# A change to a kernel

A Trainium2 kernel in raw Bass. Each change is traced through the code before it is run; then its result is given, and at the end why.

## The inputs

From the reference program:

~~~python
D_MODEL = 2048
BATCH = 1
SEQ = 256
DEPTH = 2
DEC_BATCH = 8
DEC_SEQ = 1
PAST_LEN = 1024
PAGE_SIZE = 128
N_A = DEPTH // 2
N_B = DEPTH - N_A
D_RNN = D_MODEL
N_RNN_HEADS = 8
RNN_BLOCK = D_RNN // N_RNN_HEADS
RG_CONV = 4
RG_C = 8.0
N_HEADS = 16
Q_LORA = 512
KV_LORA = 512
NOPE_DIM = 128
ROPE_DIM = 64
V_DIM = 128
ROPE_THETA = 10000.0
ATTN_SCALE = 1.0 / math.sqrt(NOPE_DIM + ROPE_DIM)
Q_BLOCK = 128
D_FF = 3 * D_MODEL
FFN_CONV = 3
EPS = 1e-6
kernel_name = "yoco_rglru_mla_convffn_step"
~~~

The reference program's inputs, by name, type and shape:

~~~text
x_prompt: float32 [1, 256, 2048]
x_sample: float32 [8, 1, 2048]
state_rglru_h: float32 [1, 8, 2048]
state_rglru_conv: float32 [1, 8, 3, 2048]
state_ffn_conv: float32 [2, 8, 2, 6144]
cache_kv_latent: float32 [80, 128, 512]
cache_k_rope: float32 [80, 128, 64]
page_table: int32 [8, 8]
norm_g: float32 [2, 4, 2048]
w_rg_in: float32 [1, 2048, 4096]
conv_rg_w: float32 [1, 4, 2048]
conv_rg_b: float32 [1, 2048]
w_rg_a: float32 [1, 8, 256, 256]
b_rg_a: float32 [1, 2048]
w_rg_i: float32 [1, 8, 256, 256]
b_rg_i: float32 [1, 2048]
rg_lambda: float32 [1, 2048]
w_rg_o: float32 [1, 2048, 2048]
kv_in_g: float32 [2048]
w_dkv: float32 [2048, 576]
kv_norm_g: float32 [512]
w_uk: float32 [512, 16, 128]
w_uv: float32 [512, 16, 128]
w_dq: float32 [1, 2048, 512]
q_norm_g: float32 [1, 512]
w_uq: float32 [1, 512, 16, 192]
w_mla_o: float32 [1, 2048, 2048]
w_ffn_g: float32 [2, 2048, 6144]
w_ffn_u: float32 [2, 2048, 6144]
ffn_conv_w: float32 [2, 3, 6144]
ffn_conv_b: float32 [2, 6144]
w_ffn_d: float32 [2, 6144, 2048]
~~~

## The kernel

This version passes the check below. Parts that the changes do not touch are left out, as marked.

~~~python
from contextlib import ExitStack
import concourse.bass as bass
from concourse import mybir
F32 = mybir.dt.float32
F32R = mybir.dt.float32r
I32 = mybir.dt.int32
ALU = mybir.AluOpType
ACT = mybir.ActivationFunctionType
AX = mybir.AxisListType
ds = bass.ds
P = 128
D = 2048
KT = D // P
S = 256
NB = 8
T = S + NB
FF = 3 * D
FT = FF // P
SECTIONS = FF // D
H = 16
NOPE, ROPE, LORA = 128, 64, 512
LT = LORA // P
PAGES, PAGE = 8, 128
PHYS = (NB * PAGES * 5) // 4
KEYS = PAGES * PAGE + NB
ATTN_SCALE = 1.0 / float(NOPE + ROPE) ** 0.5
EPS = 1e-6
RG_C = 8.0
LG = 8
RAW, SPLIT = 8, 4
FFN_CHUNKS = SECTIONS * (64 + 32)
FFN_PAIRS = SECTIONS * (16 + 8)
C_RGX = 0
C_RGY = C_RGX + 32
C_RGO = C_RGY + 32
C_FFN0 = C_RGO + 32
C_DKV = C_FFN0 + FFN_CHUNKS
C_DQ = C_DKV + 12
C_UQ = C_DQ + 8
C_UK = C_UQ + 12
C_UV = C_UK + 8
C_MO = C_UV + 8
C_FFN1 = C_MO + 32
C_END = C_FFN1 + FFN_CHUNKS
G_RGX = 0
G_RGY = G_RGX + 8
G_RGO = G_RGY + 8
G_FFN0 = G_RGO + 8
G_DKV = G_FFN0 + FFN_PAIRS
G_DQ = G_DKV + 3
G_UQ = G_DQ + 2
G_UK = G_UQ + 12
G_UV = G_UK + 8
G_MO = G_UV + 8
G_FFN1 = G_MO + 8
G_END = G_FFN1 + FFN_PAIRS
RG_ROWS = 3 * NB + 4 + 1
GATE_ROWS = 3 + NB
FF_ROWS = 2 * NB + 3 + 1
PT_RG = 0
PT_GATE = PT_RG + RG_ROWS * KT
PT_FF = PT_GATE + GATE_ROWS * KT
PT_NORM = PT_FF + 2 * FF_ROWS * FT
PT_KVIN = PT_NORM + 8 * KT
PT_KVN = PT_KVIN + KT
PT_QN = PT_KVN + LT
PT_END = PT_QN + LT
PT_TILES = -(-PT_END // P)
K_ID = 0
K_COS = K_ID + P
K_SIN = K_COS + T
K_MASK = K_SIN + T
K_OWN = K_MASK + P
K_SWAP = K_OWN + NB * NB
K_END = K_SWAP + P
# ... lines 76 to 80 left out
PAR_STEPS = 19
SQ_STEPS = 1 + 2 * (KT // 2 - 2)
N_X0, N_RGO, N_X1, N_F0, N_X2, N_C, N_CQ, N_MO, N_X3, N_F1 = range(10)
def parts(c):
    if C_DKV + 8 <= c < C_DQ:
        return 2
    if C_UQ <= c < C_UK:
        return 4 if (c - C_UQ) % 3 == 2 else 2
    return 1
def parts_before(c):
    return sum(parts(d) - 1 for d in range(C_DKV, min(c + 1, C_UK)) if d % RAW == c % RAW)
def loaded(c):
    return 16 * (c // RAW + 1 + parts_before(c))
class Semaphores:
    pass
def build(nc, I, O):
    with ExitStack() as ctx:
        def sem(name):
            return ctx.enter_context(nc.semaphore(name))
        at = [16512]
        def sb(name, shape, dt, offset=None):
            size = 4
            for n in shape[1:]:
                size *= n
            if offset is None:
                offset = at[0]
                at[0] += -(-size // 32) * 32
            assert offset + size <= 229344, (name, offset + size)
            return nc.alloc_sbuf_tensor_at(name, list(shape), dt, offset=offset)
# ... lines 110 to 114 left out
        PT = sb("PT", [P, PT_END], F32)
# ... lines 116 to 164 left out
        cT = sb("cT", [P, LT, T], F32, free_at)
# ... lines 166 to 176 left out
        qn = sb("qn", [P, H, T], F32, xn_at)
        qr = sb("qr", [P, H // 2, T], F32, xnl_at)
        mid_at = xnl_at + 4 * TILE2
        ukTh = sb("ukTh", [P, 4, LORA], F32R, h_at + 16 * LORA * 2)
        ukTl = sb("ukTl", [P, 4, LORA], F32R, h_at + 24 * LORA * 2)
        qsh = sb("qsh", [P, H, NB], F32R, mid_at + 2048)
# ... lines 183 to 185 left out
        qlat = sb("qlat", [P, LT, NB, H], F32, mid_at)
# ... lines 187 to 207 left out
        acc = [ctx.enter_context(nc.psum_tensor(f"acc{n}", [P, 512], F32)) for n in range(4)]
        mis = [ctx.enter_context(nc.psum_tensor(f"mis{n}", [P, 512], F32)) for n in range(4)]
        pT_ps, o_ps = (mis[2], acc[1]), (acc[3], mis[3])
        ident = kc[:, K_ID:K_ID + P]
# ... lines 212 to 215 left out
        def gain(l, n, j):
            c = PT_NORM + (l * 4 + n) * KT + j
            return PT[:, c:c + 1]
        def pcol(base, j):
            return PT[:, base + j:base + j + 1]
# ... lines 221 to 223 left out
        s.chunk_used = sem("chunk_used")
        s.acc_read = sem("acc_read")
# ... lines 226 to 266 left out
        s.q_step = sem("q_step")
        s.uk_turned = sem("uk_turned")
        s.uk_hi = sem("uk_hi")
        s.uk_read = sem("uk_read")
        s.qs_hi = sem("qs_hi")
        s.qs_ready = sem("qs_ready")
        s.ql_done = sem("ql_done")
        s.ql_ready = sem("ql_ready")
        s.sh_done = sem("sh_done")
        s.sh_ready = sem("sh_ready")
        s.cn_turned = sem("cn_turned")
        s.cn_ready = sem("cn_ready")
# ... lines 279 to 304 left out
        s.out_rows = sem("out_rows")
# ... lines 306 to 312 left out
        def out_plan_mid():
            for g in range(KT // 4):
                yield [rg_tail[:, 4 * g + k, :] for k in range(4)], 3 + NB, [
                    (O["p_rgc"][0, 0, :, 512 * g:512 * g + 512], 0, 3),
                    (O["s_rgc"][0, :, 2, 512 * g:512 * g + 512], 3, NB)]
            for g in range(KT // 4):
                yield [h_tail[:, 4 * g + k, :] for k in range(4)], 1 + NB, [
                    (O["p_h"][0, :, 512 * g:512 * g + 512], 0, 1),
                    (O["s_h"][0, :, 512 * g:512 * g + 512], 1, NB)]
            yield from out_plan_ff(0)
        def out_plan_ff(l):
            for g in range(FT // 4):
                yield [ff_tail[:, 4 * g + k, :] for k in range(4)], 2 + NB, [
                    (O["p_ffc"][l, 0, :, 512 * g:512 * g + 512], 0, 2),
                    (O["s_ffc"][l, :, 1, 512 * g:512 * g + 512], 2, NB)]
        def out_plan_c():
            for t in range(2):
                yield [cT[:, k, t * P:(t + 1) * P] for k in range(LT)], P, [
                    (O["p_kv"][0, t * P:(t + 1) * P, :], 0, P)]
            yield [cT[:, k, S:T] for k in range(LT)], NB, [(O["s_kv"][:, 0, :], 0, NB)]
            for t in range(2):
                yield [krT[0:ROPE, t * P:(t + 1) * P]], P, [(O["p_kr"][0, t * P:(t + 1) * P, :], 0, P)]
            yield [krT[0:ROPE, S:T]], NB, [(O["s_kr"][:, 0, :], 0, NB)]
        def out_plan_y():
            for g in range(KT // 4):
                for t in range(2):
                    yield [x[:, 4 * g + k, t * P:(t + 1) * P] for k in range(4)], P, [
                        (O["y_p"][0, t * P:(t + 1) * P, 512 * g:512 * g + 512], 0, P)]
                yield [x[:, 4 * g + k, S:T] for k in range(4)], NB, [
                    (O["y_s"][:, 0, 512 * g:512 * g + 512], 0, NB)]
        mid = list(out_plan_mid()) + list(out_plan_c())
        end = list(out_plan_ff(1)) + list(out_plan_y())
        plan = mid + end
        def sent(n):
            first = 0 if n < len(mid) else len(mid)
            sems = s.end_sent if first else s.mid_sent
            k = (n - first) % 4
            return sems[k], sum(16 * len(plan[m][2]) for m in range(first + k, n + 1, 4))
        def row_slot(n):
            return rows[:, n % 4, :] if n < len(mid) else yrows[:, (n - len(mid)) % 4, :]
        def row_width(tiles):
            return sum(t.shape[0] for t in tiles)
        def send(engine, n):
            engine.wait_ge(s.out_rows, n + 1)
            for dst, r, m in plan[n][2]:
                engine.dma_start(dst, row_slot(n)[r:r + m, 0:row_width(plan[n][0])]).then_inc(sent(n)[0], 16)
        def row_bank(n):
            return mis[n % 2] if n < len(mid) else mis[(n - len(mid)) % 3]
# ... lines 361 to 382 left out
        for base, src in row_plan:
# ... lines 384 to 391 left out
            def chunk(c, src, dst=None, off=0, part=0):
                if part == 0 and c >= RAW:
                    sp.wait_ge(s.lo_ready, off + (c - RAW + 1))
                if part == 0 and C_UK <= c - RAW < C_UV:
                    sp.wait_ge(s.chunk_used, off + (c - RAW + 1))
                dst = raw[:, c % RAW, :, :] if dst is None else dst
                sp.dma_start(dst, src).then_inc(s.raw_loaded[c % RAW], 16)
            def rows4(w, q, col, n=256):
                return w[512 * q:512 * q + 512, ds(col, n)].rearrange("(k p) n -> p k n", p=P)
            def stream(w, c0, col0, pairs):
                with sp.Fori(0, pairs // 2) as i:
                    for a in range(2):
                        for q in range(4):
                            chunk(c0 + 4 * a + q, rows4(w, q, i * 512 + (col0 + 256 * a)), off=i * 8)
# ... lines 406 to 461 left out
            def half(i, n, first):
                if not first:
                    sp.wait_ge(s.s_out, i * 2 + (n // 2 - 1))
                for g in range(4):
                    page = sp.value_load(ptab[0:1, ds(i * 16 + (4 * n + g), 1)], min_val=0, max_val=PHYS - 1)
                    sp.dma_start(cpage[:, n, g, :], ccache[ds(page, 1), :, :].rearrange("a k c -> k (a c)"))\
                        .then_inc(s.page_in[n], 16)
                    sp.dma_start(kpage[:, n, g, :], kcache[ds(page, 1), :, :].rearrange("a k c -> k (a c)"))\
                        .then_inc(s.page_in[n], 16)
# ... lines 471 to 486 left out
        MID_BEFORE, MID_STALL = 4, 6
        def mid_with(e):
            rest = len(mid) - MID_STALL
            return range(MID_STALL + rest * e // 12, MID_STALL + rest * (e + 1) // 12)
        @block.gpsimd
        def _(pool):
            for q, t, src in row_pieces[0::4]:
                pool.dma_start(ptrows[q:q + src.shape[0], t, :], src).then_inc(s.rows_in[1], 16)
            pool.dma_start(O["s_rgc"][0, :, 0:2, :], I["state_rglru_conv"][0, :, 1:3, :]).then_inc(s.shifted, 16)
            pool.dma_start(O["s_ffc"][:, :, 0, :].rearrange("l b f -> (l b) f"),
                           I["state_ffn_conv"][:, :, 1, :].rearrange("l b f -> (l b) f")).then_inc(s.shifted, 16)
            def columns(dst, base, nrows, tiles, first):
                src = PT[:, base:base + nrows * tiles].rearrange("p (r j) -> p r j", j=tiles)
                return pool.tensor_copy(dst, src[:, :, ds(first, 2)])
            def gate_weights(i, a):
                for e, w in enumerate((I["w_rg_a"], I["w_rg_i"])):
                    src = w[0, ds(i * 2 + a, 1), :, :].rearrange("h (k p) n -> p (h k) n", p=P)
                    pool.dma_start(gw[:, a, 2 * e:2 * e + 2, :], src).then_inc(s.gw_loaded[a], 16)
            def gate_columns(i, a):
                columns(gp[:, a, :, :], PT_GATE, GATE_ROWS, KT, i * 4 + 2 * a).then_inc(s.gate_par, 1)
# ... lines 507 to 526 left out
            with pool.Fori(0, 8) as i:
                columns(cwr[:, :, :], PT_RG, RG_ROWS, KT, i * 2).then_inc(s.cw_ready, 1)
                pool.wait_ge(s.acc_read, i * 2 + 2)
                pool.tensor_copy(rg_tail[:, ds(i * 2, 2), :], gs[:, :, S - 3:T]).then_inc(s.tail_saved, 1)
                pool.wait_ge(s.conv_step, i * 14 + 14)
# ... lines 532 to 537 left out
            def squares(b, g0):
                done = SQ_STEPS * b
                for j in range(KT // 2 - 1):
                    pool.wait_ge(s.acc_read, 2 * (g0 + j + 1))
                    tiles = f[:, 2 * j:2 * j + 2, :]
                    if j == 0:
# ... lines 544 to 554 left out
            def ffn(l, cs0, cw0):
                with pool.Fori(0, SECTIONS) as sec:
                    with pool.Fori(0, 8) as i:
                        pool.wait_ge(s.conv_step, sec * 80 + i * 10 + cs0)
                        columns(cwf[:, :, :], PT_FF + l * FF_ROWS * FT, FF_ROWS, FT, sec * 16 + i * 2)\
                            .then_inc(s.cw_ready, 1)
                        g = G_FFN0 if l == 0 else G_FFN1
                        pool.wait_ge(s.acc_read, sec * 48 + i * 4 + (2 * g + 2))
                        pool.tensor_copy(ff_tail[:, ds(sec * 16 + i * 2, 2), :], gs[:, :, S - 2:T])\
                            .then_inc(s.tail_saved, 1)
# ... lines 565 to 573 left out
            squares(3, G_END - KT // 2)
            pool.wait_ge(s.shifted, 32)
        def split_width(c):
            return P if C_DKV + 8 <= c < C_DQ else 256
        @block.scalar
        def _(act):
            def split(c, off=0):
                act.wait_ge(s.raw_loaded[c % RAW], (off * 2) + loaded(c))
                if c >= SPLIT:
                    act.wait_ge(s.chunk_used, off + (c - SPLIT + 1))
                n = split_width(c)
                act.activation(hi[:, c % SPLIT, :, 0:n], raw[:, c % RAW, :, 0:n], ACT.Copy).then_inc(s.hi_ready, 1)
            def high_pair(src, done, tile):
                for m in range(2):
                    act.wait_ge(s.h_full, done + (m + 1))
                    act.activation(hh[:, ds(tile + m, 1), :], src[:, m:m + 1, :], ACT.Copy).then_inc(s.h_hi, 1)
            def norm(src, sq_to, tiles):
                act.activation(sq_to[:, 0:tiles, :], src[:, 0:tiles, :], ACT.Square).then_inc(s.sq_done, 1)
            def root(n, features):
                act.wait_ge(s.stat_ready, n + 1)
                if n:
                    act.wait_ge(s.rstd_ready, n)
                act.activation(rms[:, :], mis[3][:, 0:T], ACT.Sqrt, scale=1.0 / features, bias=eps[:, 0:1])\
                    .then_inc(s.rms_ready, 1)
            def scaled(dst, base, xt):
                for j in range(KT):
                    act.wait_ge(s.x_tile, xt + j + 1)
                    act.activation(dst[:, j, :], x[:, j, :], ACT.Copy, scale=PT[:, base + j:base + j + 1])\
                        .then_inc(s.xn_hi, 1)
# ... lines 603 to 618 left out
            for n in range(6):
                act.wait_ge(s.turned, n + 1)
                w = min(512, PT_END - 512 * n)
                act.activation(PT[:, 512 * n:512 * n + w], mis[n % 4][:, 0:w], ACT.Copy).then_inc(s.pt_ready, 1)
            act.wait_ge(s.pt_ready, 6)
            for c in range(4):
# ... lines 625 to 652 left out
            def gate_root(i, b):
                act.wait_ge(s.gate_th, i * 4 + (2 * b + 2))
                if b:
                    act.wait_ge(s.gate_step, i * 16 + 8 * b)
                act.activation(sq[:, :, :], ta_of[b % 2][:, :, :], ACT.Sqrt).then_inc(s.gate_root, 1)
            def gelu_pair(i, a, gates_follow=True, root_follows=True):
                if root_follows:
                    gate_root(i, a + 1)
                if gates_follow:
                    gate_tanhs(i, a + 2)
                for c in range(4):
                    split(C_RGY + 4 + 4 * a + c, off=i * 8)
                for m in range(2):
                    act.wait_ge(s.acc_read, i * 4 + (2 * a + 2 * G_RGY + m + 1))
                    act.activation(ge[:, m, :], gs[:, m, :], ACT.Gelu_apprx_tanh).then_inc(s.gelu_done, 1)
                high_pair(ge, i * 4 + 2 * a, i * 4 + 2 * a)
                act.wait_ge(s.h_ready, i * 4 + (2 * a + 2))
# ... lines 670 to 680 left out
            def block_norm(b, n_f, acc_done, rows_first=()):
                act.wait_ge(s.acc_read, acc_done)
                norm(f[:, KT - 2:KT, :], sq_last, 2)
                for n in rows_first:
                    rows_out(n)
                root(n_f, D)
            def section(l, c0, h0, sec):
                def pair(i, lead=True):
                    if lead:
                        for c in range(4):
                            split(c0 + 4 + c, off=i * 8)
                    act.wait_ge(s.conv_step, i * 10 + (80 * sec + (CS_FFN0, CS_FFN1)[l] + 10))
                    for m in range(2):
                        act.activation(ge[:, m, :], cv[:, m, :], ACT.Gelu_apprx_tanh).then_inc(s.gelu_done, 1)
                    for c in range(4):
                        split(c0 + 8 + c, off=i * 8)
                    high_pair(us, i * 2 + (16 * sec + h0), i * 2)
                if sec == 0:
                    pair(0, lead=False)
                with act.Fori(1 if sec == 0 else 0, 8) as i:
                    pair(i)
                last = sec == SECTIONS - 1 and l == 1
                with act.Fori(0, 3 if last else 4) as i:
                    for c in range(8):
                        split(c0 + 68 + c, off=i * 8)
# ... lines 706 to 708 left out
            def ffn(l, c0, h0):
                for sec in range(SECTIONS):
                    section(l, c0 + 96 * sec, h0, sec)
# ... lines 712 to 717 left out
            scaled(hh, PT_NORM + 4 * KT, 32)
            root(N_X2, D)
            for c in range(C_DKV + 8, C_DKV + 16):
                split(c)
            act.wait_ge(s.acc_read, 2 * G_DKV + 4)
            norm(pre, sqs, LT)
            for c in range(C_DQ + 4, C_DQ + 8):
                split(c)
            root(N_C, LORA)
            for c in range(C_DQ + 8, C_DQ + 12):
                split(c)
                if c == C_DQ + 9:
                    act.wait_ge(s.c_step, LT)
                    act.activation(cTh[:, :, :], cT[:, :, :], ACT.Copy).then_inc(s.c_hi, 1)
            def rows_out(n):
                act.wait_ge(s.out_turned, n + 1)
                if 4 <= n < len(mid) or n >= len(mid) + 4:
                    act.wait_ge(*sent(n - 4))
                tiles, m, _ = plan[n]
                w = row_width(tiles)
                act.activation(row_slot(n)[0:m, 0:w], row_bank(n)[0:m, 0:w], ACT.Copy).then_inc(s.out_rows, 1)
            for n in range(2):
                rows_out(n)
            act.wait_ge(s.acc_read, 2 * G_UQ)
            norm(preq, sqs, LT)
            for n in range(2, MID_BEFORE):
                rows_out(n)
            root(N_CQ, LORA)
            for n in range(MID_BEFORE, MID_STALL):
                rows_out(n)
            act.wait_ge(s.c_step, 2 * LT)
            act.activation(cqh[:, :, :], preq[:, :, :], ACT.Copy).then_inc(s.c_hi, 1)
            for e in range(12):
                split(C_UQ + 4 + e)
                for n in mid_with(e):
                    rows_out(n)
            act.wait_ge(s.cn_turned, 1)
            act.activation(cnew[:, :], mis[0][0:NB, :], ACT.Copy).then_inc(s.cn_ready, 1)
            act.wait_ge(s.sh_done, 1)
            shifted = mis[1][0:ROPE, 0:NB * H // 2].rearrange("p (g b) -> p b g", b=NB)
            heads = qrs[:, :, :].rearrange("p b (g e) -> p b g e", e=2)
            act.activation(heads[:, :, :, 1], shifted, ACT.Copy).then_inc(s.sh_ready, 1)
            act.activation(heads[:, :, :, 0], qr[0:ROPE, :, S:T].rearrange("p g b -> p b g"), ACT.Copy)\
                .then_inc(s.sh_ready, 1)
            act.activation(qsh[:, :, :], qn[:, :, S:T], ACT.Copy).then_inc(s.qs_hi, 1)
            def latent_queries(u):
                for m in range(2):
                    h = 2 * u + m
                    act.wait_ge(s.ql_done, h + 1)
                    src = mis[2 + m][:, 0:LT * NB].rearrange("p (c b) -> p c b", b=NB)
                    act.activation(qlat[:, :, :, h], src, ACT.Copy).then_inc(s.ql_ready, 1)
            for u in range(8):
                split(C_UK + 4 + u)
                for m in range(2):
                    h = 2 * u + m
                    act.wait_ge(s.uk_turned, h + 1)
                    if u >= 2:
                        act.wait_ge(s.ql_done, h - 3)
                    act.activation(ukTh[:, h % 4, :], mis[m][:, :], ACT.Copy).then_inc(s.uk_hi, 1)
                if u:
                    latent_queries(u - 1)
            latent_queries(7)
            act.wait_ge(s.ql_ready, H)
            act.wait_ge(s.sh_ready, 2)
            def sample_step(i, b, pages, post):
                if pages:
                    if b:
                        act.wait_ge(s.s_scored, i * 2 + b)
                    act.activation(qb[:, :, :], qlat[:, :, ds(i * 2 + b, 1), :].rearrange("p c a h -> p c (a h)"),
                                   ACT.Copy).then_inc(s.qb_ready, 1)
                    act.activation(qrb[:, :], qrs[:, ds(i * 2 + b, 1), :].rearrange("p a h -> p (a h)"),
                                   ACT.Copy).then_inc(s.qb_ready, 1)
                for g in range(PAGES):
                    if pages:
                        act.wait_ge(s.pg_turned, i * 16 + (8 * b + g + 1))
                        act.activation(ctp[:, g % 2, :, :].rearrange("p c k -> p (c k)"), acc[g % 2][:, :],
                                       ACT.Copy).then_inc(s.pg_c, 1)
                    if post and g == 1:
                        act.wait_ge(s.s_step, i * 12 + (6 * b - 1))
                        act.activation(sp_[:, :], sp_[:, :], ACT.Exp, scale=ATTN_SCALE, bias=stats[0:H, 1:2],
                                       accum_out=stats[0:H, 2:3]).then_inc(s.s_exp, 1)
                    if post and g == 3:
                        act.wait_ge(s.s_turned, i * 2 + b)
                        act.activation(spT[:, 0:PAGES, :].rearrange("p g h -> p (g h)"), mis[2][:, 0:PAGES * H],
                                       ACT.Copy).then_inc(s.s_pT, 1)
                        act.activation(spT[0:NB, PAGES, :], mis[2][0:NB, PAGES * H:(PAGES + 1) * H],
                                       ACT.Copy).then_inc(s.s_pT, 1)
            sample_step(0, 0, True, False)
            with act.Fori(0, NB // 2 - 1) as i:
                sample_step(i, 1, True, True)
                sample_step(i, 2, True, True)
            sample_step(0, NB - 1, True, True)
            sample_step(0, NB, False, True)
            def exps(h):
                k = h % 2
                act.wait_ge(s.sm_step, 6 * h + 5)
                act.activation(sm[:, k, 0:P], sm[:, k, 0:P], ACT.Exp, scale=ATTN_SCALE,
                               bias=stats[:, 8 * k + 2:8 * k + 3],
                               accum_out=stats[:, 8 * k + 4:8 * k + 5]).then_inc(s.sm_exp, 1)
                act.activation(sm[:, k, P:3 * P], sm[:, k, P:3 * P], ACT.Exp, scale=ATTN_SCALE,
                               bias=stats[:, 8 * k + 3:8 * k + 4],
                               accum_out=stats[:, 8 * k + 5:8 * k + 6]).then_inc(s.sm_exp, 1)
            act.wait_ge(s.ol_ready, NB)
            act.activation(olh[:, :, :, :], olat[:, :, :, :], ACT.Copy).then_inc(s.ol_hi, 1)
            def heads_out(h):
                act.wait_ge(s.o_ps, h + 1)
                act.activation(hh[:, h, :], o_ps[h % 2][:, 0:T], ACT.Copy).then_inc(s.o_hi, 1)
                if h % 2:
                    split(C_UV + 4 + h // 2)
            exps(0)
            for h in range(H):
# ... lines 829 to 833 left out
                if h >= 2:
                    act.wait_ge(s.o_ps, h - 1)
                act.activation(pTs[:, h % 2, :], pT_ps[h % 2][:, 0:3 * P], ACT.Copy).then_inc(s.pT_ready, 1)
            heads_out(H - 1)
            with act.Fori(0, 4) as i:
# ... lines 839 to 848 left out
        def _(dve):
            def split(c, off=0):
                dve.wait_ge(s.hi_ready, off + (c + 1))
                n = split_width(c)
                dve.tensor_tensor(lo[:, c % SPLIT, :, 0:n], raw[:, c % RAW, :, 0:n],
                                  hi[:, c % SPLIT, :, 0:n].bitcast(F32), ALU.subtract).then_inc(s.lo_ready, 1)
            par = [0]
            def par_op(ins):
                par[0] += 1
                ins.then_inc(s.par_step, 1)
                dve.wait_ge(s.par_step, par[0])
            def row_sums(sq_from):
                dve.tensor_reduce(ssum[:, :], sq_from.rearrange("p j t -> p t j"), AX.X, ALU.add)\
                    .then_inc(s.sum_ready, 1)
            def inverse(n, out):
                dve.wait_ge(s.rms_ready, n + 1)
                dve.reciprocal(out[:, :], rms[:, :]).then_inc(s.rstd_ready, 1)
                dve.wait_ge(s.rstd_ready, n + 1)
            def mean_square(n, sq_from, out):
                dve.wait_ge(s.sq_done, n + 1)
                row_sums(sq_from)
                inverse(n, out)
            def low(dst, dst_hi, base, j, n):
                dve.wait_ge(s.xn_hi, n + j + 1)
                dve.scalar_tensor_tensor(out=dst[:, j, :], in0=x[:, j, :], scalar=PT[:, base + j:base + j + 1],
                                         in1=dst_hi[:, j, :].bitcast(F32), op0=ALU.mult, op1=ALU.subtract)\
                    .then_inc(s.xn_ready, 1)
            def evac(ins):
                ins.then_inc(s.acc_read, 1)
            def low_pair(src, done, tile):
                for m in range(2):
                    dve.wait_ge(s.h_hi, done + (m + 1))
                    dve.tensor_tensor(hl[:, ds(tile + m, 1), :], src[:, m:m + 1, :],
                                      hh[:, ds(tile + m, 1), :].bitcast(F32), ALU.subtract).then_inc(s.h_ready, 1)
# ... lines 883 to 914 left out
            def ramp_low(n, base, j, xn0, c0):
                low(xnl, xnh, base, j, xn0)
                if j == 11:
                    split(c0 + 4)
                if j == 15:
                    split(c0 + 5)
                if j == KT - 1:
                    split(c0 + 6)
                    dve.wait_ge(s.sq_done, n + 1)
                    row_sums((sq_h if n == N_X0 else f)[:, :, :])
                    split(c0 + 7)
# ... lines 926 to 928 left out
            def conv_pairs(i, leads=(0, 1)):
                for a in range(2):
# ... lines 931 to 936 left out
                    dve.wait_ge(s.cw_ready, i * 2 + (a + 1))
                    dve.wait_ge(s.acc_read, i * 4 + (2 * a + 2))
                    def f_tile(m, u, v, i=i, a=a):
                        return f[:, ds(i * 4 + (2 * a + m), 1), u:v].rearrange("p a t -> p (a t)")
# ... lines 941 to 970 left out
                def step(ins):
                    ins.then_inc(s.gate_step, 1)
# ... lines 973 to 1011 left out
            def project(c0, g0):
                with dve.Fori(0, 4) as i:
                    for a in range(2):
                        for c in range(4):
                            split(c0 + 4 + 4 * a + c, off=i * 8)
                        dve.wait_ge(s.chunk_used, i * 8 + (c0 + 4 * a + 4))
                        for m in range(2):
                            evac(dve.tensor_copy(f[:, ds(i * 4 + (2 * a + m), 1), :].rearrange("p a t -> p (a t)"),
                                                 acc[(2 * (g0 + a) + m) % 4][:, 0:T]))
            def last_add(j):
                dve.wait_ge(s.fnorm, 16 * 3 + j + 1)
                dve.tensor_tensor(x[:, j, :], x[:, j, :], f[:, j, :], ALU.add).then_inc(s.x_odd, 1)
# ... lines 1024 to 1045 left out
            def section(l, c0, g0, h0, sec):
                acc_g, acc_u = 2 * (g0 % 2), 2 * ((g0 + 1) % 2)
                def pair(i, lead=True):
# ... lines 1049 to 1056 left out
                    dve.wait_ge(s.cw_ready, i + (8 * sec + (9, 33)[l]))
                    dve.wait_ge(s.acc_read, i * 4 + (2 * g0 + 2))
                    conv_pair(gs, lambda m, u, v: cv[:, m, u:v], 3, cwf, i * 10 + (80 * sec + (CS_FFN0, CS_FFN1)[l]))
                    for c in range(4):
# ... lines 1061 to 1064 left out
                    for m in range(2):
                        dve.wait_ge(s.gelu_done, i * 2 + (16 * sec + h0 + m + 1))
                        dve.wait_ge(s.acc_read, i * 4 + (2 * g0 + 3 + m))
                        dve.tensor_tensor(us[:, m, :], us[:, m, :], ge[:, m, :], ALU.mult).then_inc(s.h_full, 1)
                    low_pair(us, i * 2 + (16 * sec + h0), i * 2)
# ... lines 1070 to 1091 left out
            def ffn(l, c0, g0, h0):
                for sec in range(SECTIONS):
                    section(l, c0 + 96 * sec, g0 + 24 * sec, h0, sec)
            project(C_RGO, G_RGO)
            dve.wait_ge(s.acc_read, 2 * G_FFN0)
            block_norm(0, PT_NORM + KT, N_RGO,
                       lambda j: ramp_low(N_X1, PT_NORM + 2 * KT, j, XN_1, C_FFN0))
            inverse(N_X1, rx)
            ffn(0, C_FFN0, G_FFN0, H_FFN0)
            dve.wait_ge(s.acc_read, 2 * G_DKV)
            block_norm(1, PT_NORM + 3 * KT, N_F0,
                       lambda j: ramp_low(N_X2, PT_KVIN, j, XN_KV, C_DKV))
# ... lines 1104 to 1106 left out
            def copies(g, dst, c_last, scale=True):
                dve.wait_ge(s.chunk_used, c_last + 1)
                for m in range(2):
                    src = acc[2 * (g % 2) + m][:, 0:T]
                    if scale:
                        evac(dve.tensor_tensor(dst(m), src, rx[:, :], ALU.mult))
                    else:
                        evac(dve.tensor_copy(dst(m), src))
# ... lines 1115 to 1121 left out
            g = G_DKV + 2
            dve.tensor_tensor(prk[:, :], acc[2 * (g % 2)][:, 0:T], rx[:, :], ALU.mult).then_inc(s.acc_read, 2)
            dve.wait_ge(s.sq_done, N_C + 1)
            row_sums(sqs[:, :, :])
# ... lines 1126 to 1153 left out
            def rope(j):
                dve.wait_ge(s.q_rot, j + 1)
                dve.tensor_tensor(rot[:, j % 2, :], qr[:, j, :], cos_, ALU.mult).then_inc(s.q_step, 1)
                dve.wait_ge(s.q_step, 3 * j + 1)
                dve.tensor_tensor(qr[:, j, :], mis[2 + j % 2][:, 0:T], sin_, ALU.mult).then_inc(s.q_step, 1)
                dve.wait_ge(s.q_step, 3 * j + 2)
                dve.tensor_tensor(qr[:, j, :], qr[:, j, :], rot[:, j % 2, :], ALU.add).then_inc(s.q_step, 1)
            for g4 in range(4):
                for e in range(3):
# ... lines 1163 to 1174 left out
            dve.tensor_tensor(qsl[:, :, :], qn[:, :, S:T], qsh[:, :, :].bitcast(F32), ALU.subtract)\
                .then_inc(s.qs_ready, 1)
            for u in range(8):
                split(C_UK + 4 + u)
                for m in range(2):
                    h = 2 * u + m
                    dve.wait_ge(s.uk_hi, h + 1)
                    dve.tensor_tensor(ukTl[:, h % 4, :], mis[m][:, :], ukTh[:, h % 4, :].bitcast(F32), ALU.subtract)\
                        .then_inc(s.uk_read, 1)
                dve.wait_ge(s.chunk_used, C_UK + u + 1)
                for m in range(2):
                    evac(dve.tensor_copy(kn[:, 2 * u + m, :], acc[2 * ((G_UK + u) % 2) + m][:, 0:S]))
            def sample_step(i, b, pages, post):
                def key(g):
                    if pages:
                        dve.wait_ge(s.pg_turned, i * 16 + (8 * b + g + 1))
                        dve.tensor_copy(krp[:, g % 2, :], acc[2 + g % 2][0:ROPE, 0:P]).then_inc(s.pg_k, 1)
                def after(n):
                    dve.wait_ge(s.s_step, i * 12 + (6 * (b - 1) + n))
                if post:
                    dve.wait_ge(s.s_scored, i * 2 + b)
                    dve.tensor_copy(sp_[:, 0:512], mis[0][0:H, :]).then_inc(s.s_step, 1)
                    dve.tensor_copy(sp_[:, 512:1024], mis[1][0:H, :]).then_inc(s.s_step, 1)
                    own = kc[0:H, ds(i * 2 * NB + (K_OWN + (b - 1) * NB), NB)]
                    dve.tensor_tensor(sp_[:, 1024:KEYS], mis[2][0:H, 0:NB], own, ALU.add).then_inc(s.s_step, 1)
                key(0)
                if post:
                    after(3)
                    dve.tensor_reduce(stats[0:H, 0:1], sp_[:, :], AX.X, ALU.max).then_inc(s.s_step, 1)
                    after(4)
                    dve.tensor_scalar(stats[0:H, 1:2], stats[0:H, 0:1], -ATTN_SCALE, None, ALU.mult)\
                        .then_inc(s.s_step, 1)
                key(1)
                key(2)
                if post:
                    dve.wait_ge(s.s_exp, i * 2 + b)
                    dve.reciprocal(stats[0:H, 3:4], stats[0:H, 2:3]).then_inc(s.s_step, 1)
                key(3)
                key(4)
                if post:
                    dve.wait_ge(s.s_out, i * 2 + b)
                    after(6)
                    dve.tensor_scalar(sout[:, :], mis[3][0:H, :], stats[0:H, 3:4], None, ALU.mult)\
                        .then_inc(s.s_norm, 1)
                key(5)
                key(6)
                if post:
                    dve.wait_ge(s.so_turned, i * 2 + b)
                    dve.tensor_copy(olat[:, :, :, ds(i * 2 + (b - 1), 1)].rearrange("p c h b -> p c (h b)"),
                                    mis[2][:, 256:256 + LT * H].rearrange("p (c h) -> p c h", c=LT))\
                        .then_inc(s.ol_ready, 1)
                key(7)
# ... lines 1227 to 1248 left out
            def values(u):
                dve.wait_ge(s.chunk_used, C_UV + u + 1)
                if u >= 2:
                    dve.wait_ge(s.o_ps, 2 * (u - 1))
                dve.tensor_copy(Vs[:, u % 2, :, :].rearrange("p m n -> p (m n)"), acc[2 * ((G_UV + u) % 2)][:, :])\
                    .then_inc(s.acc_read, 2)
            def heads_out(h):
                dve.wait_ge(s.o_hi, h + 1)
                dve.tensor_tensor(hl[:, h, :], o_ps[h % 2][:, 0:T], hh[:, h, :].bitcast(F32), ALU.subtract)\
                    .then_inc(s.o_ready, 1)
                if h % 2:
                    split(C_UV + 4 + h // 2)
# ... lines 1261 to 1280 left out
            project(C_MO, G_MO)
            dve.wait_ge(s.acc_read, 2 * G_FFN1)
            block_norm(2, PT_NORM + 5 * KT, N_MO,
                       lambda j: ramp_low(N_X3, PT_NORM + 6 * KT, j, XN_3, C_FFN1))
            inverse(N_X3, rx)
            ffn(1, C_FFN1, G_FFN1, H_FFN1)
            dve.wait_ge(s.acc_read, 2 * G_END)
            block_norm(3, PT_NORM + 7 * KT, N_F1, None)
        @block.tensor
        def _(pe):
            def mm3(out, wh, wl, xh, xl, start, stop):
                pe.matmul(out, wh, xh, start=start, stop=False)
                pe.matmul(out, wh, xl, start=False, stop=False)
                return pe.matmul(out, wl, xh, start=False, stop=stop)
            def group(c, n, g, xh, xl, ready, g_off=0, c_off=0, tiles=2, between=None):
                if isinstance(g_off, int):
                    if g + g_off >= 2:
                        pe.wait_ge(s.acc_read, 2 * (g + g_off - 1))
                else:
                    pe.wait_ge(s.acc_read, g_off * 2 + 2 * (g - 1))
                for q in range(n):
                    if between and q == 2:
# ... lines 1303 to 1313 left out
            def stream(c0, g0, xh, xl, ready, first=0):
                if first:
                    for a in range(2):
                        group(c0 + 4 * a, 4, g0 + a, xh, xl, ready)
                with pe.Fori(first, 4) as i:
                    for a in range(2):
                        group(c0 + 4 * a, 4, g0 + a, xh, xl, ready, g_off=i * 2, c_off=i * 8)
            def xn(base):
                return lambda q: pe.wait_ge(s.xn_ready, base + 4 * (q + 1))
            def row_sum(n):
                pe.wait_ge(s.sum_ready, n + 1)
                pe.matmul(mis[3][:, 0:T], ones[:, :], ssum[:, :], start=True, stop=True).then_inc(s.stat_ready, 1)
            pe.wait_ge(s.const_in, 16)
            pe.wait_ge(s.rows_in[0], 16 * (len(row_pieces) - len(row_pieces[0::4])))
            pe.wait_ge(s.rows_in[1], 16 * len(row_pieces[0::4]))
            for n in range(6):
                if n >= 4:
# ... lines 1331 to 1337 left out
            for j in range(KT):
# ... lines 1339 to 1344 left out
                for t in range(2):
                    pe.transpose(bank[:, P * t:P * t + P], xrows[:, t, P * j:P * j + P], ident)
                pe.transpose(bank[:, S:T], xsrows[:, P * j:P * j + P], ident[0:NB, 0:NB]).then_inc(s.turned, 1)
            pe.wait_ge(s.ones_set, 2)
            for a in range(2):
# ... lines 1350 to 1353 left out
            def gates(i, b):
                a = b % 2
                pe.wait_ge(s.gw_loaded[a], i * 32 + 32 * (b // 2 + 1))
                if b:
                    pe.wait_ge(s.gate_tanh, i * 8 + 4 * b)
                for e in range(2):
                    for m in range(2):
                        for k in range(2):
                            last = pe.matmul(mis[2 * e + m][:, 0:T], gw[:, a, 2 * e + k, m * P:m * P + P],
                                             f[:, ds(i * 4 + (2 * b + k), 1), :].rearrange("p a t -> p (a t)"),
                                             start=k == 0, stop=k == 1)
                last.then_inc(s.gates, 1)
            def gelu_pair(i, a, following=True):
                if following:
                    gates(i, a + 2)
                group(C_RGY + 4 * a, 4, G_RGY + a, xnh, xnl, xn(XN_0), g_off=i * 2, c_off=i * 8)
# ... lines 1370 to 1379 left out
            def ffn(c00, g00, h0, xbase, n_x):
                for sec in range(SECTIONS):
                    c0, g0 = c00 + 96 * sec, g00 + 24 * sec
                    def pair(i, between=None):
                        group(c0, 4, g0, xnh, xnl, xn(xbase), g_off=i * 2, c_off=i * 8)
                        group(c0 + 4, 4, g0 + 1, xnh, xnl, xn(xbase), g_off=i * 2, c_off=i * 8, between=between)
                    if sec == 0:
                        pair(0, lambda: row_sum(n_x))
                    with pe.Fori(1 if sec == 0 else 0, 8) as i:
                        pair(i)
                    stream(c0 + 64, g0 + 16, hh, hl, lambda q: pe.wait_ge(s.h_ready, 16 * sec + h0 + 4 * (q + 1)))
# ... lines 1391 to 1396 left out
            def turn_key():
                pe.wait_ge(s.acc_read, 2 * G_DQ)
                pe.matmul(mis[2][:, 0:T], swap, prk[:, :], start=True, stop=True).then_inc(s.kr_rot, 1)
            for a in range(2):
                group(C_DQ + 4 * a, 4, G_DQ + a, hh, hl, xn(XN_Q), between=turn_key if a else lambda: row_sum(N_C))
            def turn_out(n):
                if n >= 2:
                    pe.wait_ge(s.out_rows, n - 1 if n < len(mid) + 3 else n - 2)
                tiles, m, _ = plan[n]
                col = 0
                for t in tiles:
                    w = t.shape[0]
                    last = pe.transpose(row_bank(n)[0:m, col:col + w], t, ident[0:w, 0:w])
                    col += w
                last.then_inc(s.out_turned, 1)
            pe.wait_ge(s.tail_saved, 32)
            pe.wait_ge(s.ht_saved, 8)
            for n in range(MID_BEFORE):
                turn_out(n)
            row_sum(N_CQ)
            for n in range(MID_BEFORE, MID_STALL):
                turn_out(n)
            def rotate(j):
                pe.wait_ge(s.acc_read, 2 * (G_UQ + 3 * (j // 2) + 3))
                if j >= 2:
                    pe.wait_ge(s.q_step, 3 * (j - 1))
                else:
                    pe.wait_ge(s.kr_step, 3)
                pe.matmul(mis[2 + j % 2][:, 0:T], swap, qr[:, j, :], start=True, stop=True).then_inc(s.q_rot, 1)
            for g4 in range(4):
                for e in range(3):
                    g = G_UQ + 3 * g4 + e
                    group(C_UQ + 3 * g4 + e, 1, g, cqh, cql, lambda q: pe.wait_ge(s.c_ready, 2))
                    if e == 0 and g4:
                        rotate(2 * g4 - 2)
                        rotate(2 * g4 - 1)
                    for n in mid_with(3 * g4 + e):
                        turn_out(n)
            pe.wait_ge(s.acc_read, 2 * G_UK)
            rotate(6)
            rotate(7)
            pe.wait_ge(s.q_step, 24)
            pe.wait_ge(s.out_rows, len(mid))
            for k in range(LT):
                last = pe.transpose(mis[0][0:NB, P * k:P * k + P], cT[:, k, S:T], ident)
            last.then_inc(s.cn_turned, 1)
            pe.matmul(mis[1][0:ROPE, 0:NB * H // 2], ident[:, ROPE:P], qr[:, :, S:T].rearrange("p g b -> p g b"),
                      start=True, stop=True).then_inc(s.sh_done, 1)
            pe.wait_ge(s.cn_ready, 1)
            pe.wait_ge(s.sh_ready, 1)
            pe.wait_ge(s.out_rows, len(mid))
            def latent_queries(u):
                for m in range(2):
                    h = 2 * u + m
                    pe.wait_ge(s.uk_read, h + 1)
                    if u >= 1:
                        pe.wait_ge(s.ql_ready, h - 1)
                    for k in range(4):
                        w = (slice(None), h % 4, slice(P * k, P * k + P))
                        last = mm3(mis[2 + m][:, NB * k:NB * k + NB], ukTh[w], ukTl[w], qsh[:, h, :], qsl[:, h, :],
                                   start=True, stop=True)
                    last.then_inc(s.ql_done, 1)
            pe.wait_ge(s.qs_ready, 1)
            for u in range(8):
                c = C_UK + u
                pe.wait_ge(s.lo_ready, c + 1)
                for m in range(2):
                    if u >= 1:
                        pe.wait_ge(s.uk_read, 2 * u - 1 + m)
                    for k in range(4):
                        last = pe.transpose(mis[m][:, P * k:P * k + P], raw[:, c % RAW, k, P * m:P * m + P], ident)
                    last.then_inc(s.uk_turned, 1)
                pe.wait_ge(s.acc_read, 2 * (G_UK + u - 1))
                for m in range(2):
                    for k in range(4):
                        w = (slice(None), c % SPLIT, k, slice(m * P, m * P + P))
                        last = mm3(acc[2 * ((G_UK + u) % 2) + m][:, 0:S], hi[w], lo[w], cTh[:, k, 0:S],
                                   cTl[:, k, 0:S], start=k == 0, stop=k == 3)
                last.then_inc(s.chunk_used, 1)
                if u:
                    latent_queries(u - 1)
            latent_queries(7)
            pe.wait_ge(s.acc_read, 2 * G_UV)
            pe.wait_ge(s.ql_ready, H)
            def sample_step(i, b, pages, post):
                a, k2 = b % 2, (b - 1) % 2
                def turn_page(g):
                    if g % 4 == 0:
                        pe.wait_ge(s.page_in[2 * a + g // 4], i * 128 + 128 * (b // 2 + 1))
                    for k in range(LT):
                        pe.transpose(acc[g % 2][:, P * k:P * k + P],
                                     cpage[:, 2 * a + g // 4, g % 4, P * k:P * k + P], ident)
                    pe.transpose(acc[2 + g % 2][0:ROPE, 0:P], kpage[:, 2 * a + g // 4, g % 4, :], ident)\
                        .then_inc(s.pg_turned, 1)
                def score_page(g):
                    pe.wait_ge(s.pg_c, i * 16 + (8 * b + g + 1))
                    pe.wait_ge(s.pg_k, i * 16 + (8 * b + g + 1))
                    out = mis[g // 4][0:H, P * (g % 4):P * (g % 4) + P]
                    for k in range(LT):
                        pe.matmul(out, qb[:, k, :], ctp[:, g % 2, k, :], start=k == 0, stop=False)
                    return pe.matmul(out, qrb[:, :], krp[:, g % 2, :], start=False, stop=True)
                if pages:
                    turn_page(0)
                    pe.wait_ge(s.qb_ready, i * 4 + (2 * b + 2))
                for g in range(PAGES):
                    if pages:
                        if g + 1 < PAGES:
                            turn_page(g + 1)
                        score_page(g)
                    if post and g == 2:
                        pe.wait_ge(s.s_exp, i * 2 + b)
                        pe.matmul(mis[2][:, 0:H], sp_[:, 0:P], ident[0:H, 0:H], start=True, stop=True)
                        for p in range(1, PAGES):
                            pe.transpose(mis[2][:, H * p:H * p + H], sp_[:, P * p:P * p + P], ident[0:H, 0:H])
                        pe.transpose(mis[2][0:NB, PAGES * H:PAGES * H + H], sp_[:, PAGES * P:KEYS],
                                     ident[0:H, 0:H]).then_inc(s.s_turned, 1)
                    if post and g == 3:
                        pe.wait_ge(s.s_pT, i * 4 + 2 * b)
                        for p in range(PAGES):
                            pe.matmul(mis[3][0:H, :], spT[:, p, :], cpage[:, 2 * k2 + p // 4, p % 4, :],
                                      start=p == 0, stop=False)
                        pe.matmul(mis[3][0:H, :], spT[0:NB, PAGES, :], cnew[:, :], start=False, stop=True)\
                            .then_inc(s.s_out, 1)
                    if post and g == 5:
                        pe.wait_ge(s.s_norm, i * 2 + b)
                        pe.matmul(mis[2][:, 256:256 + H], sout[:, 0:P], ident[0:H, 0:H], start=True, stop=True)
                        for k in range(1, LT):
                            last = pe.transpose(mis[2][:, 256 + H * k:256 + H * k + H], sout[:, P * k:P * k + P],
                                                ident[0:H, 0:H])
                        last.then_inc(s.so_turned, 1)
                if pages:
                    new = mis[2][0:H, 0:NB]
                    if post:
                        pe.wait_ge(s.ol_ready, i * 2 + b)
                    for k in range(LT):
                        pe.matmul(new, qb[:, k, :], cT[:, k, S:T], start=k == 0, stop=False)
                    pe.matmul(new, qrb[:, :], krT[0:ROPE, S:T], start=False, stop=True).then_inc(s.s_scored, 1)
            sample_step(0, 0, True, False)
            with pe.Fori(0, NB // 2 - 1) as i:
# ... lines 1536 to 1538 left out
            def value_pair(u):
                c, g = C_UV + u, G_UV + u
                pe.wait_ge(s.lo_ready, c + 1)
                pe.wait_ge(s.acc_read, 2 * (g - 1))
                for m in range(2):
                    for k in range(4):
                        keys = slice(m * P, m * P + P)
                        ah, al = cTh[:, k, keys], cTl[:, k, keys]
                        out = acc[2 * (g % 2)][:, 256 * m:256 * m + 256]
                        last = mm3(out, ah, al, hi[:, c % SPLIT, k, :], lo[:, c % SPLIT, k, :], k == 0, k == 3)
                last.then_inc(s.chunk_used, 1)
# ... lines 1550 to 1552 left out
            def scores(h):
                out = mis[h % 2]
                half = slice(ROPE * (h % 2), ROPE * (h % 2) + ROPE)
                for q in range(2):
                    o = out[:, P * q:P * q + P * (q + 1)]
                    pe.matmul(o, qn[:, h, P * q:P * q + P], kn[:, h, 0:P * (q + 1)], start=True, stop=False)
                    last = pe.matmul(o, qr[half, h // 2, P * q:P * q + P], krT[half, 0:P * (q + 1)],
                                     start=False, stop=True)
                last.then_inc(s.scored, 1)
            def output(h):
                u = h // 2
                pe.wait_ge(s.pT_ready, h + 1)
                pe.wait_ge(s.acc_read, 2 * (G_UV + u + 1))
                if h >= 2:
                    pe.wait_ge(s.o_ready, h - 1)
# ... lines 1568 to 1607 left out
_INS = ["x_prompt", "x_sample", "state_rglru_h", "state_rglru_conv", "state_ffn_conv", "cache_kv_latent",
# ... lines 1609 to 1611 left out
_OUTS = {"y_p": (1, S, D), "y_s": (NB, 1, D), "p_h": (1, 1, D), "s_h": (1, NB, D), "p_rgc": (1, 1, 3, D),
# ... lines 1613 to 1631 left out
def kernel(**inputs):
# ... lines 1633 to 1637 left out
    for name in _INS:
        a = np.ascontiguousarray(inputs[name])
        arrays[f"in_{name}"] = a
        ins[name] = nc.dram_tensor(f"in_{name}", a.shape, mybir.dt.from_np(a.dtype), kind="ExternalInput").ap()
    arrays["in_consts"] = shape_constants()
    ins["consts"] = nc.dram_tensor("in_consts", (P, K_END), F32, kind="ExternalInput").ap()
    for name, shape in _OUTS.items():
        outs[name] = nc.dram_tensor(f"out_{name}", shape, F32, kind="ExternalOutput").ap()
# ... lines 1646 to 1649 left out
~~~

## The check

Each version is built for the chip and then run in the instruction-level simulator with its race detector on. The run must end, and the outputs must be finite and agree with the reference within bounds. A version can fail by a data race, a semaphore race, a deadlock, NaN or inf, wrong values, a read of memory that it has not written, or a refusal by the build. The simulator fills memory that was never written with NaN and refuses most reads of bytes that still belong to an earlier tile.

## Change 1, to the kernel above

~~~diff
--- before.py
+++ after.py
@@ -751,6 +751,23 @@
                 split(C_UQ + 4 + e)
                 for n in mid_with(e):
                     rows_out(n)
+            act.activation(qsh[:, :, :], qn[:, :, S:T], ACT.Copy).then_inc(s.qs_hi, 1)
+            def latent_queries(u):
+                for m in range(2):
+                    h = 2 * u + m
+                    act.wait_ge(s.ql_done, h + 1)
+                    src = mis[2 + m][:, 0:LT * NB].rearrange("p (c b) -> p c b", b=NB)
+                    act.activation(qlat[:, :, :, h], src, ACT.Copy).then_inc(s.ql_ready, 1)
+            for u in range(8):
+                split(C_UK + 4 + u)
+                for m in range(2):
+                    h = 2 * u + m
+                    act.wait_ge(s.uk_turned, h + 1)
+                    if u >= 2:
+                        act.wait_ge(s.ql_done, h - 3)
+                    act.activation(ukTh[:, h % 4, :], mis[m][:, :], ACT.Copy).then_inc(s.uk_hi, 1)
+                if u:
+                    latent_queries(u - 1)
             act.wait_ge(s.cn_turned, 1)
             act.activation(cnew[:, :], mis[0][0:NB, :], ACT.Copy).then_inc(s.cn_ready, 1)
             act.wait_ge(s.sh_done, 1)
@@ -759,23 +776,6 @@
             act.activation(heads[:, :, :, 1], shifted, ACT.Copy).then_inc(s.sh_ready, 1)
             act.activation(heads[:, :, :, 0], qr[0:ROPE, :, S:T].rearrange("p g b -> p b g"), ACT.Copy)\
                 .then_inc(s.sh_ready, 1)
-            act.activation(qsh[:, :, :], qn[:, :, S:T], ACT.Copy).then_inc(s.qs_hi, 1)
-            def latent_queries(u):
-                for m in range(2):
-                    h = 2 * u + m
-                    act.wait_ge(s.ql_done, h + 1)
-                    src = mis[2 + m][:, 0:LT * NB].rearrange("p (c b) -> p c b", b=NB)
-                    act.activation(qlat[:, :, :, h], src, ACT.Copy).then_inc(s.ql_ready, 1)
-            for u in range(8):
-                split(C_UK + 4 + u)
-                for m in range(2):
-                    h = 2 * u + m
-                    act.wait_ge(s.uk_turned, h + 1)
-                    if u >= 2:
-                        act.wait_ge(s.ql_done, h - 3)
-                    act.activation(ukTh[:, h % 4, :], mis[m][:, :], ACT.Copy).then_inc(s.uk_hi, 1)
-                if u:
-                    latent_queries(u - 1)
             latent_queries(7)
             act.wait_ge(s.ql_ready, H)
             act.wait_ge(s.sh_ready, 2)
@@ -1432,19 +1432,6 @@
                         rotate(2 * g4 - 1)
                     for n in mid_with(3 * g4 + e):
                         turn_out(n)
-            pe.wait_ge(s.acc_read, 2 * G_UK)
-            rotate(6)
-            rotate(7)
-            pe.wait_ge(s.q_step, 24)
-            pe.wait_ge(s.out_rows, len(mid))
-            for k in range(LT):
-                last = pe.transpose(mis[0][0:NB, P * k:P * k + P], cT[:, k, S:T], ident)
-            last.then_inc(s.cn_turned, 1)
-            pe.matmul(mis[1][0:ROPE, 0:NB * H // 2], ident[:, ROPE:P], qr[:, :, S:T].rearrange("p g b -> p g b"),
-                      start=True, stop=True).then_inc(s.sh_done, 1)
-            pe.wait_ge(s.cn_ready, 1)
-            pe.wait_ge(s.sh_ready, 1)
-            pe.wait_ge(s.out_rows, len(mid))
             def latent_queries(u):
                 for m in range(2):
                     h = 2 * u + m
@@ -1456,7 +1443,7 @@
                         last = mm3(mis[2 + m][:, NB * k:NB * k + NB], ukTh[w], ukTl[w], qsh[:, h, :], qsl[:, h, :],
                                    start=True, stop=True)
                     last.then_inc(s.ql_done, 1)
-            pe.wait_ge(s.qs_ready, 1)
+            pe.wait_ge(s.out_rows, len(mid))
             for u in range(8):
                 c = C_UK + u
                 pe.wait_ge(s.lo_ready, c + 1)
@@ -1473,11 +1460,26 @@
                         last = mm3(acc[2 * ((G_UK + u) % 2) + m][:, 0:S], hi[w], lo[w], cTh[:, k, 0:S],
                                    cTl[:, k, 0:S], start=k == 0, stop=k == 3)
                 last.then_inc(s.chunk_used, 1)
-                if u:
+                if u == 0:
+                    pe.wait_ge(s.acc_read, 2 * G_UK)
+                    rotate(6)
+                    rotate(7)
+                    pe.wait_ge(s.q_step, 24)
+                else:
+                    pe.wait_ge(s.qs_ready, 1)
                     latent_queries(u - 1)
+            pe.wait_ge(s.uk_read, H)
+            pe.wait_ge(s.q_step, 24)
+            for k in range(LT):
+                last = pe.transpose(mis[0][0:NB, P * k:P * k + P], cT[:, k, S:T], ident)
+            last.then_inc(s.cn_turned, 1)
+            pe.matmul(mis[1][0:ROPE, 0:NB * H // 2], ident[:, ROPE:P], qr[:, :, S:T].rearrange("p g b -> p g b"),
+                      start=True, stop=True).then_inc(s.sh_done, 1)
             latent_queries(7)
             pe.wait_ge(s.acc_read, 2 * G_UV)
             pe.wait_ge(s.ql_ready, H)
+            pe.wait_ge(s.sh_ready, 2)
+            pe.wait_ge(s.cn_ready, 1)
             def sample_step(i, b, pages, post):
                 a, k2 = b % 2, (b - 1) % 2
                 def turn_page(g):
~~~

### Trace

1. The hunks.
 - Scalar, first hunk: `qsh` from `qn[:, :, S:T]` (+1 `qs_hi`), the definition of `latent_queries` and the u loop (`split`, `ukTh` from `mis[0]`/`mis[1]`, `uk_hi`, `qlat` from `mis[2]`/`mis[3]`) move above `act.wait_ge(s.cn_turned, 1)`.
 - Scalar, second hunk: those lines leave their old place; `latent_queries(7)` stays after the `cnew` and `qrs` copies.
 - Tensor, third hunk: the block with the `acc_read` wait, rotate(6), rotate(7), the `q_step` 24 wait, the `cnew` transposes into `mis[0]`, the shift matmul into `mis[1]` and the `cn_ready`/`sh_ready` waits goes.
 - Tensor, fourth: before the u loop, `qs_ready` 1 becomes `out_rows` len(mid).
 - Tensor, fifth: u = 0 ends with rotate(6) and rotate(7); u >= 1 waits `qs_ready`; after the loop come `uk_read` H, `q_step` 24, the `cnew` transposes and the shift; `sh_ready` 2 and `cn_ready` 1 are waited for before the samples.

2. Constants. `len(mid)` is 4 + 4 + 12 + 6 = 26. `mid_with(11)` is range(6 + 20*11//12, 26) = 24, 25. C_UK = C_UQ + 12 and G_UK = G_UQ + 12. Of the three groups in each g4, the third carries 4 parts per chunk and the others 2; rotate(j) waits for acc_read 2*(G_UQ + 3*(j//2) + 3), that is, through the third group, before reading `qr[:, j, :]`. So the third group gives `qr`, and the first two give `qn`, two heads each. The last `qn` pair, heads 14 and 15, is group G_UQ + 10. The DVE body in this loop is partly left out (lines 1163 to 1174), but `copies` is printed: `evac(dve.tensor_tensor(dst(m), src, rx[:, :], ALU.mult))` with +1 `acc_read` per tile.

3. Does the earlier `qsh` copy still have its producer ordered? Its source `qn[:, :, S:T]` covers all 16 heads and is filled by VectorE. In the passing code ScalarE had first waited for `cn_turned`. TensorE incremented that after `pe.wait_ge(s.acc_read, 2 * G_UK)`, so every UQ group had been evacuated. That wait no longer precedes the copy. What remains is listed next.
 - `split(C_UQ + 15)`: `chunk_used` >= C_UQ + 15 - 4 + 1 = C_UQ + 12. This means TensorE has consumed all 12 UQ chunks. It says nothing of VectorE's copies out of PSUM for groups G_UQ + 10 and G_UQ + 11, which start on this same semaphore (`dve.wait_ge(s.chunk_used, c_last + 1)`).
 - the same split's `raw_loaded`: sync issued chunk C_UQ + 15 after `lo_ready` >= C_UQ + 8, that is, VectorE's split of C_UQ + 7, an early subtraction.
 - `rows_out(25)`: `out_turned` >= 26, plus `sent(21)`, a DMA that followed `out_rows`.

4. How far does `out_turned` 26 carry? TensorE's turn_out(25) follows group G_UQ + 11. That group opened with `pe.wait_ge(s.acc_read, 2 * (g + g_off - 1))` = 2*(G_UQ + 10): evacuations of groups through G_UQ + 9. The rotations in g4 = 3 are rotate(4) and rotate(5), which wait for 2*(G_UQ + 9) and q_step 9 and 12, all earlier. turn_out(25) itself waits for out_rows 24, a ScalarE count. The left-out part of `group` is inside its chunk loop; its `ready` argument here is `c_ready` 2, and its matmuls need the split of C_UQ + 11, which VectorE has to make ahead of that group. Nothing printed adds a wait for group G_UQ + 10's evacuation.

5. Could VectorE's split order give it instead? For TensorE to use chunk C_UQ + 11, `lo_ready` has to reach C_UQ + 12. ScalarE's loop splits C_UQ + 4 + e at trip e, and VectorE's printed uk loop starts at C_UK + 4, so its twelve UQ trips likewise cover C_UQ + 4 to C_UQ + 15. C_UQ + 11 belongs to trip 7, while the evacuation of group 10 belongs to trip 10. The lead of four chunks leaves the evacuation of heads 14 and 15 unordered with everything ScalarE waited for.

6. The race in a concrete order: TensorE finishes group 10 and raises `chunk_used`; VectorE may still be in rope(4) or rope(5), or in a split; TensorE runs group 11 and turns rows 24 and 25; ScalarE copies the rows and goes straight to `act.activation(qsh[:, :, :], qn[:, :, S:T], ACT.Copy)`. VectorE's two writes of `qn[:, 14:16, :]` are on another queue with no semaphore between. The Trainium skill (the architecture overview) states that engines run in parallel and synchronise only through semaphores, unsynchronised access to the same memory being a hazard. TensorE's new `acc_read` 2*G_UK wait stands after u = 0 and releases nothing that ScalarE waits for before `qsh`. So the read of heads 14 and 15 is unordered with their write.

7. Does the new order deadlock? u = 0 on TensorE needs `lo_ready` C_UK + 1 (from the UQ trips), out_rows 26 and acc_read 2*(G_UK - 1), none of which needs rotate(6). Then rotate(6) and (7) let rope(6), rope(7) reach q_step 24. VectorE's `qsl` needs `qs_hi`, which ScalarE gives without waiting for TensorE's u loop. At u = 1, uk_read 1 needs VectorE's split(C_UK + 4) and ScalarE's, which needs `chunk_used` C_UK + 1, raised at u = 0. At u = 7, latent_queries(6) is served on both sides before ScalarE meets `cn_turned`. TensorE reaches the transposes with uk_read 16, which ScalarE's loop already fed. No cycle in the printed lines.

8. PSUM banks. u = 0 writes `mis[0]` and `mis[1]`, freed by out_rows 26. Rotations use `mis[2]` and `mis[3]`; q_step 24 precedes latent_queries(0). The later `cnew` transposes enter `mis[0]` and the shift enters `mis[1]` after uk_read 16, which also covers ScalarE's copies, since VectorE subtracts after `uk_hi`. The sample scores reuse both banks only after `sh_ready` 2 and `cn_ready` 1. `sh_ready` 2 also orders both halves of `qrs`. These close.

9. Other moved reads. `ukTh` is still gated by `uk_turned` and, from u = 2, by ql_done h - 3; h = 4 waits for 1. `qr[0:ROPE, :, S:T]` is read after `sh_done`, which follows q_step 24. `qlat` waits for `ql_done`. The addresses of `cnew` and `qrs` are left out, so any aliasing there is not judged.

10. Weighing: banks and progress hold in the printed lines. The `qsh` copy lost the `cn_turned` wait, its only link to the evacuation of group G_UQ + 10. Stale heads would also give wrong values, but the race detector should meet the unordered access to `qn` first. The forecast is a data race; the residual doubt lies in the left-out VectorE and `group` lines.

Verdict before the run: it fails with a data race (chance of passing: 6 in 100).

### Result

The version failed with a data race.

~~~text
RaceCondition: Single-core race (core 0)
READ(qn_103) without proper synchronization with prior op WRITE(qn_103) which is DVE instruction #1365, but this READ is only synchronized with DVE instructions through #1357.
Prior Instruction I-6546 : DVE TensorCopy wait:S[chunk_used]>=415 out=[dt.float32@qn_103_set+3696:[[4224, 128], [1, 264]]] in=[dt.float32@acc2_set:[[512, 128], [1, 264]]]  update:S[acc_read]++1
Current Instruction I-3572 : ACT Activation out=[dt.float32r@qsh_107_set:[[128, 128], [1, 128]]] in=[dt.float32@qn_103_set+256:[[4224, 128], [264, 16], [1, 8]], 0, 1, 0] func=ActivationFunctionType.Copy  update:S[qs_hi]++1
~~~

## Trying a fix

Steps 3 to 6 of the trace found this fault. The READ is ACT I-3572, the `qsh` copy; the WRITE is DVE #1365, I-6546, a TensorCopy into `qn_103` after `chunk_used` 415. ACT's waits cover DVE only through #1357. ScalarE needs its own `acc_read` wait.

~~~diff
--- before.py
+++ after.py
@@ -752,4 +752,5 @@
                 for n in mid_with(e):
                     rows_out(n)
+            act.wait_ge(s.acc_read, 2 * G_UK)
             act.activation(qsh[:, :, :], qn[:, :, S:T], ACT.Copy).then_inc(s.qs_hi, 1)
             def latent_queries(u):
~~~

`acc_read` 2*G_UK counts every UQ evacuation, all made by VectorE in order, so all sixteen heads are covered. TensorE's rotate(6) waits for the same count, and VectorE's last evacuation needs splits and rows that ScalarE has already served and nothing that ScalarE does after this wait, so no cycle arises. The remaining risk is an aliased buffer in the left-out lines that relied on the old `cn_turned` or `q_step` order. Chance of passing: 84 in 100.

The patched version passed the check.

The pass bears out the missing order on `qn`; the patched version was not run on a chip. The wait cures the fault and keeps the change's move. It also waits for group G_UQ + 11, which the copy does not read; 2 * (G_UQ + 11) would cover `qn`. ScalarE gives up any overlap of the copy with that evacuation. TensorE could instead take that wait before turn_out(25), so a wait on ScalarE is not the only cure; that form was not run. The forecast's account of VectorE's last evacuation rests partly on left-out lines.

## Why change 1 failed

The rule, from the Trainium skill's architecture overview, is that engines synchronise only through semaphores, so a count that TensorE raises on using a chunk does not order VectorE's evacuation of the result. Before the change, `act.wait_ge(s.cn_turned, 1)` and `act.wait_ge(s.sh_done, 1)` protected the copy; TensorE raised both after `pe.wait_ge(s.acc_read, 2 * G_UK)`. A chip could read stale heads in the same way; not run.

The trace in hindsight. The forecast was right. Steps 3 to 6 decided it.

Step 10 is false in "the `cn_turned` wait, its only link": `act.wait_ge(s.sh_done, 1)` also stood before the copy, and `sh_done` also follows `acc_read` 2 * G_UK.

Step 2 quoted the `tensor_tensor` branch of `copies`; the message shows a TensorCopy. Step 5 inferred VectorE's UQ split order, and step 6 its place in rope, from left-out lines; the message confirms the missing order but not that timing.

The patched version passed, which bears out steps 7 to 9 for the simulator.

To carry over. When a copy on one engine moves ahead of a wait, list the other engines' reads and writes that the wait ordered against the bytes the copy touches; a semaphore showing TensorE consumed a chunk does not show that VectorE has evacuated the result.
